# Right half of the last normalised activation turned by DMA transposes of 16-bit planes instead of by the tensor engine, before the PLE gate

A Trainium2 kernel in raw Bass, reviewed for correctness before it was run.

## The reference

~~~python
import jax, jax.numpy as jnp
from jax import lax
import numpy as np
D_MODEL = 2048
BATCH = 1
SEQ = 256
DEPTH = 1
N_HEADS_MLA = 8
Q_LORA = 512
KV_LORA = 256
MLA_NOPE = 128
MLA_ROPE = 64
MLA_V = 128
MLA_QK = MLA_NOPE + MLA_ROPE
DIL_GROUPS = ((128, 1), (512, 4), (2048, 16))
N_DIL_GROUPS = len(DIL_GROUPS)
N_HEADS_DIL = 8
DIL_HEAD = 128
DIL_ROT = DIL_HEAD // 4
ROPE_THETA = 500000.0
D_FF = 5632
PLE_DIM = 256
EPS = 1e-6
Q_BLOCK = 128
NEG = -1e30
OFF_CQ = 0
OFF_CKV = OFF_CQ + Q_LORA
OFF_KR = OFF_CKV + KV_LORA
OFF_DIL = OFF_KR + MLA_ROPE
DIL_QKV = N_DIL_GROUPS * 3 * N_HEADS_DIL * DIL_HEAD
OFF_GATE = OFF_DIL + DIL_QKV
N_BRANCH = 2
D_IN = OFF_GATE + N_BRANCH * D_MODEL
kernel_name = "hybrid_mla_dilated_gated_macaron"
def rmsnorm(x, g):
    xf = x.astype(jnp.float32)
    y = xf * lax.rsqrt(jnp.mean(xf * xf, axis=-1, keepdims=True) + EPS)
    return (y * g.astype(jnp.float32)).astype(x.dtype)
def rope(x, pos):
    rd = x.shape[-1]
    half = rd // 2
    inv = ROPE_THETA ** (-jnp.arange(half, dtype=jnp.float32) * 2.0 / rd)
    ang = pos.astype(jnp.float32)[..., None] * inv
    cos = jnp.cos(ang)[:, :, None, :]
    sin = jnp.sin(ang)[:, :, None, :]
    xf = x.astype(jnp.float32)
    x1, x2 = xf[..., :half], xf[..., half:]
    return jnp.concatenate([x1 * cos - x2 * sin, x2 * cos + x1 * sin], axis=-1).astype(x.dtype)
def swiglu(h, wg, wu, wd):
    return (jax.nn.silu(h @ wg) * (h @ wu)) @ wd
def causal_block_attention(q, k, v):
    B, S, H, Dq = q.shape
    nq = S // Q_BLOCK
    qb = q.reshape(B, nq, Q_BLOCK, H, Dq).transpose(1, 0, 2, 3, 4)
    starts = jnp.arange(nq, dtype=jnp.int32) * Q_BLOCK
    kpos = jnp.arange(S, dtype=jnp.int32)
    def one_block(args):
        qi, s0 = args
        sc = jnp.einsum('bqhd,bkhd->bhqk', qi, k).astype(jnp.float32)
        qpos = s0 + jnp.arange(Q_BLOCK, dtype=jnp.int32)
        mask = kpos[None, :] <= qpos[:, None]
        pr = jax.nn.softmax(jnp.where(mask[None, None], sc, NEG), axis=-1)
        return jnp.einsum('bhqk,bkhd->bqhd', pr.astype(v.dtype), v)
    out = lax.map(one_block, (qb, starts))
    return out.transpose(1, 0, 2, 3, 4).reshape(B, S, H, v.shape[-1])
def dilated_window_attention(q, k, v, dil, n):
    B, S, H, Dh = q.shape
    L = S // dil
    Lp = -(-L // n) * n
    nb = Lp // n
    def phase_major(t):
        t = t.reshape(B, L, dil, H, Dh).transpose(0, 2, 1, 3, 4)
        return jnp.pad(t, ((0, 0), (0, 0), (0, Lp - L), (0, 0), (0, 0)))
    def windows(t):
        t = jnp.pad(phase_major(t), ((0, 0), (0, 0), (n, 0), (0, 0), (0, 0)))
        t = t.reshape(B, dil, nb + 1, n, H, Dh)
        return jnp.concatenate([t[:, :, :-1], t[:, :, 1:]], axis=3)
    qb = phase_major(q).reshape(B, dil, nb, n, H, Dh)
    kw = windows(k)
    vw = windows(v)
    sc = jnp.einsum('brnqhc,brnkhc->brnhqk', qb, kw).astype(jnp.float32)
    i = jnp.arange(n)[:, None]
    j = jnp.arange(2 * n)[None, :]
    dist = i + n - j
    band = (dist >= 0) & (dist <= n)
    keyok = ((jnp.arange(nb)[:, None] - 1) * n + jnp.arange(2 * n)[None, :]) >= 0
    valid = (band[None] & keyok[:, None, :])[None, None, :, None]
    m = jnp.max(jnp.where(valid, sc, NEG), axis=-1)
    e = jnp.where(valid, jnp.exp(sc - m[..., None]), 0.0)
    l = jnp.sum(e, axis=-1)
    o = jnp.einsum('brnhqk,brnkhc->brnqhc', (e / l[..., None]).astype(v.dtype), vw)
    o = o.reshape(B, dil, Lp, H, Dh)[:, :, :L].transpose(0, 2, 1, 3, 4).reshape(B, S, H, Dh)
    def back(s):
        s = s.transpose(0, 1, 2, 4, 3).reshape(B, dil, Lp, H)[:, :, :L]
        return s.transpose(0, 2, 1, 3).reshape(B, S, H)
    return o, back(m), back(l)
def setup_inputs(seed: int = 0) -> dict:
    key = jax.random.key(seed)
    ks = jax.random.split(key, 32)
    f32 = jnp.float32
    def nrm(k, shape, fan):
        return jax.random.normal(k, shape, f32) * fan ** -0.5
    def gain(k, shape):
        return 1.0 + 0.1 * jax.random.normal(k, shape, f32)
    Dp = DEPTH
    return {
        "x": jax.random.normal(ks[0], (BATCH, SEQ, D_MODEL), f32),
        "p": jax.random.normal(ks[1], (DEPTH, BATCH, SEQ, PLE_DIM), f32),
        "positions": jnp.arange(SEQ, dtype=jnp.int32)[None, :]
        + jax.random.randint(ks[2], (BATCH, 1), 0, 4096, dtype=jnp.int32),
        "g_ffn1": gain(ks[3], (Dp, D_MODEL)),
        "w1_gate": nrm(ks[4], (Dp, D_MODEL, D_FF), D_MODEL),
        "w1_up": nrm(ks[5], (Dp, D_MODEL, D_FF), D_MODEL),
        "w1_down": nrm(ks[6], (Dp, D_FF, D_MODEL), D_FF),
        "g_mix": gain(ks[7], (Dp, D_MODEL)),
        "w_in": nrm(ks[8], (Dp, D_MODEL, D_IN), D_MODEL),
        "g_cq": gain(ks[9], (Dp, Q_LORA)),
        "w_uq": nrm(ks[10], (Dp, Q_LORA, N_HEADS_MLA * MLA_QK), Q_LORA),
        "g_ckv": gain(ks[11], (Dp, KV_LORA)),
        "w_ukv": nrm(ks[12], (Dp, KV_LORA, N_HEADS_MLA * (MLA_NOPE + MLA_V)), KV_LORA),
        "g_q_mla": gain(ks[13], (Dp, MLA_QK)),
        "g_k_mla": gain(ks[14], (Dp, MLA_QK)),
        "g_q_dil": gain(ks[15], (Dp, N_DIL_GROUPS, DIL_HEAD)),
        "g_k_dil": gain(ks[16], (Dp, N_DIL_GROUPS, DIL_HEAD)),
        "w_br_mla": nrm(ks[17], (Dp, N_HEADS_MLA * MLA_V, D_MODEL), N_HEADS_MLA * MLA_V),
        "w_br_dil": nrm(ks[18], (Dp, N_HEADS_DIL * DIL_HEAD, D_MODEL), N_HEADS_DIL * DIL_HEAD),
        "w_o": nrm(ks[19], (Dp, D_MODEL, D_MODEL), D_MODEL),
        "g_ffn2": gain(ks[20], (Dp, D_MODEL)),
        "w2_gate": nrm(ks[21], (Dp, D_MODEL, D_FF), D_MODEL),
        "w2_up": nrm(ks[22], (Dp, D_MODEL, D_FF), D_MODEL),
        "w2_down": nrm(ks[23], (Dp, D_FF, D_MODEL), D_FF),
        "g_ple": gain(ks[24], (Dp, D_MODEL)),
        "w_ple_gate": nrm(ks[25], (Dp, D_MODEL, D_MODEL), D_MODEL),
        "w_ple_proj": nrm(ks[26], (Dp, PLE_DIM, D_MODEL), PLE_DIM),
    }
def reference(x, p, positions, g_ffn1, w1_gate, w1_up, w1_down, g_mix, w_in, g_cq, w_uq,
              g_ckv, w_ukv, g_q_mla, g_k_mla, g_q_dil, g_k_dil, w_br_mla, w_br_dil, w_o,
              g_ffn2, w2_gate, w2_up, w2_down, g_ple, w_ple_gate, w_ple_proj):
    B, S, _ = x.shape
    scale_mla = MLA_QK ** -0.5
    scale_dil = DIL_HEAD ** -0.5
    for i in range(DEPTH):
        x = x + 0.5 * swiglu(rmsnorm(x, g_ffn1[i]), w1_gate[i], w1_up[i], w1_down[i])
        h = rmsnorm(x, g_mix[i])
        proj = h @ w_in[i]
        cq = rmsnorm(proj[..., OFF_CQ:OFF_CKV], g_cq[i])
        q = (cq @ w_uq[i]).reshape(B, S, N_HEADS_MLA, MLA_QK)
        ckv = rmsnorm(proj[..., OFF_CKV:OFF_KR], g_ckv[i])
        kv = (ckv @ w_ukv[i]).reshape(B, S, N_HEADS_MLA, MLA_NOPE + MLA_V)
        k_nope, v = kv[..., :MLA_NOPE], kv[..., MLA_NOPE:]
        k_rope = jnp.broadcast_to(proj[:, :, None, OFF_KR:OFF_DIL], (B, S, N_HEADS_MLA, MLA_ROPE))
        k = jnp.concatenate([k_nope, k_rope], axis=-1)
        q = rmsnorm(q, g_q_mla[i])
        k = rmsnorm(k, g_k_mla[i])
        q = jnp.concatenate([q[..., :MLA_NOPE], rope(q[..., MLA_NOPE:], positions)], axis=-1) * scale_mla
        k = jnp.concatenate([k[..., :MLA_NOPE], rope(k[..., MLA_NOPE:], positions)], axis=-1)
        o_mla = causal_block_attention(q, k, v).reshape(B, S, N_HEADS_MLA * MLA_V)
        dqkv = proj[..., OFF_DIL:OFF_GATE].reshape(B, S, N_DIL_GROUPS, 3, N_HEADS_DIL, DIL_HEAD)
        outs, ms, ls = [], [], []
        for g, (win, dil) in enumerate(DIL_GROUPS):
            qg = rmsnorm(dqkv[:, :, g, 0], g_q_dil[i, g])
            kg = rmsnorm(dqkv[:, :, g, 1], g_k_dil[i, g])
            vg = dqkv[:, :, g, 2]
            qg = jnp.concatenate([rope(qg[..., :DIL_ROT], positions), qg[..., DIL_ROT:]], axis=-1) * scale_dil
            kg = jnp.concatenate([rope(kg[..., :DIL_ROT], positions), kg[..., DIL_ROT:]], axis=-1)
            o, m, l = dilated_window_attention(qg, kg, vg, dil, win // dil)
            outs.append(o)
            ms.append(m)
            ls.append(l)
        m_all = jnp.stack(ms, axis=0)
        l_all = jnp.stack(ls, axis=0)
        wgt = l_all * jnp.exp(m_all - jnp.max(m_all, axis=0, keepdims=True))
        wgt = wgt / jnp.sum(wgt, axis=0, keepdims=True)
        o_dil = jnp.einsum('gbsh,gbshc->bshc', wgt.astype(x.dtype), jnp.stack(outs, axis=0))
        o_dil = o_dil.reshape(B, S, N_HEADS_DIL * DIL_HEAD)
        gates = jax.nn.sigmoid(proj[..., OFF_GATE:].reshape(B, S, N_BRANCH, D_MODEL))
        merged = gates[:, :, 0] * (o_mla @ w_br_mla[i]) + gates[:, :, 1] * (o_dil @ w_br_dil[i])
        x = x + merged @ w_o[i]
        x = x + 0.5 * swiglu(rmsnorm(x, g_ffn2[i]), w2_gate[i], w2_up[i], w2_down[i])
        ple_gate = jax.nn.sigmoid(rmsnorm(x, g_ple[i]) @ w_ple_gate[i])
        x = x + ple_gate * (p[i] @ w_ple_proj[i])
    return x
_drawn_inputs = setup_inputs
def setup_inputs(seed=0):
    import zlib
    import numpy as np
    out = dict(_drawn_inputs(seed))
    spreads = {}
    factors = {'g_cq': 6.361,
     'g_ckv': 4.235,
     'g_q_mla': 6.081,
     'g_k_mla': 6.695,
     'g_q_dil': 6.84,
     'g_k_dil': 7.211,
     'g_ple': 37.093,
     'g_ffn2': 3.411}
    for name, (base, spread) in spreads.items():
        noise = np.random.default_rng([zlib.crc32(name.encode()), seed]).standard_normal(out[name].shape)
        drawn = base * np.exp(spread * noise) if base else spread * noise
        out[name] = __import__('jax').numpy.asarray(drawn.astype(out[name].dtype))
    for name, factor in factors.items():
        out[name] = (out[name] * factor).astype(out[name].dtype)
    return out
~~~

## The kernel before

This version passed the check below.

Parts that the change does not touch are left out, as marked.

~~~python
from contextlib import ExitStack
import concourse.bass as bass
from concourse import mybir
ALU = mybir.AluOpType
ACT = mybir.ActivationFunctionType
AX_X = mybir.AxisListType.X
F32 = mybir.dt.float32
F32R = mybir.dt.float32r
BF16 = mybir.dt.bfloat16
I32 = mybir.dt.int32
U16 = mybir.dt.uint16
ds = bass.ds
P = 128
BANK = 512
SLOTS = 4
UNIT = 1024
EPS = 1e-6
PRIMED = 1
WARM = 6
ROUND = 1.5 * 2.0 ** 23
TWO_PI_1 = 6.28125
TWO_PI_2 = 0.0019340515136718750
TWO_PI_3 = 6.283185307179586 - TWO_PI_1 - TWO_PI_2
PI_DOWN = 3.1415925
# ... lines 25 to 36 left out
def hybrid_layer(nc, out, x, p, positions, g_ffn1, w1_gate, w1_up, w1_down, g_mix, w_in, g_cq, w_uq,
# ... lines 38 to 40 left out
    _, S, D = x.shape
    FF = w1_gate.shape[2]
    PLE = p.shape[3]
    LQ, LKV = g_cq.shape[1], g_ckv.shape[1]
    QK = g_q_mla.shape[1]
    GROUPS, HD = g_q_dil.shape[1:]
    NOPE = HD
    ROPE = QK - NOPE
    H = w_br_dil.shape[1] // HD
    ROT = HD // 4
    LAT = LQ + LKV + ROPE
    OFF_GATE = LAT + GROUPS * 3 * H * HD
    NF = inverse_frequencies.shape[1]
    T, KD, KF = S // P, D // P, FF // P
    HQ, HK = H * QK // 2, H * (NOPE + HD) // 2
    assert T == 2 and D == 2 * UNIT and H * HD == UNIT and NF == ROPE // 2 + ROT // 2
    SCALE_MLA, SCALE_DIL = QK ** -0.5, HD ** -0.5
    NG = LQ // P + LKV // P
    FFN_TURNS, FFN_BODY = FF // BANK, 2 * KD // 2
    MERGE_TURNS, MERGE_BODY = D // BANK, 2 * (KD // 2 + H // 2)
# ... lines 61 to 65 left out
    UNITS = sum(counts)
    DOWN_ORDER = (0, 1, 2, 11, 3, 4, 16, 5, 17, 6, 18, 7, 19, 8, 20, 9, 21, 10, 12, 13, 14, 15)
    DOWN_PAIRS = (11, 16, 17, 18, 19, 20, 21)
    LAST_FAST = 2 * DOWN_ORDER.index(DOWN_PAIRS[-1])
    EARLY_CHUNKS = 8
    assert sorted(DOWN_ORDER) == list(range(KF // 2))
    assert all(n % SLOTS == 0 for n in counts)
    with ExitStack() as ctx:
        def sem(name):
            return ctx.enter_context(nc.semaphore(name))
        def sb(name, shape, dt=F32):
            return ctx.enter_context(nc.sbuf_tensor(name, shape, dt))
        ps = ctx.enter_context(nc.psum_tensor("ps", [P, 8, BANK], F32))
# ... lines 79 to 90 left out
        KB = 1024
        front = -(-nc.sbuf_base // KB) * KB
        base = front + 96 * KB
        room = nc.sbuf_top - base
        def whole(name, where, shape, dt=F32):
            return nc.alloc_sbuf_tensor_at(name, shape, dt, offset=front + where)
        res = whole("res", 0, [P, T, D])
# ... lines 98 to 116 left out
        FH, FL = at("FH", 0, [P, 4, 3, P], F32R), at("FL", 6 * KB, [P, 4, 3, P], F32R)
        sums, ends = at("sums", 12 * KB, [P, 4, BANK]), at("ends", 20 * KB, [P, 4, BANK])
        TH, TL = at("TH", 28 * KB, [P, 4, BANK], F32R), at("TL", 36 * KB, [P, 4, BANK], F32R)
# ... lines 120 to 155 left out
        tok_T = [at(f"tok_T{t}", (88 + 4 * t) * KB, [P, 2, H, P], U16) for t in range(T)]
        ropeA, ropeB = (at(n, 96 * KB + 512 * j, [P, H, ROT // 2]) for j, n in enumerate(("ropeA", "ropeB")))
        prob_d, pT_d = at("prob_d", 88 * KB, [P, 2, 6 * P]), at("pT_d", 94 * KB, [P, 6 * P])
        sg_first = at("sg_first", 97 * KB, [P, T, BANK])
        od = at("od", 16 * KB, [P, H, 2, S], F32R)
        odh, odl = od[:, :, 0, :], od[:, :, 1, :]
        mTh, mTl = at("mTh", 48 * KB, [P, KD, S], F32R), at("mTl", 64 * KB, [P, KD, S], F32R)
        mR = at("mR", 64 * KB, [P, KD, S])
        mR_16 = mR[:, :, :].bitcast(U16).rearrange("p k (s b) -> p k s b", b=2)
        am = at("am", 80 * KB, [P, T, BANK])
        planes_m = at("planes_m", 80 * KB, [P, T, 2, BANK], U16)
        ends_m = at("ends_m", 84 * KB, [P, 4, BANK])
        TH_m, TL_m = at("TH_m", 32 * KB, [P, 4, BANK], F32R), at("TL_m", 40 * KB, [P, 4, BANK], F32R)
        sums_m = at("sums_m", 40 * KB, [P, 4, BANK])
        whole_m, forms_m = at("whole_m", 32 * KB, [P, 3, 2, S]), at("forms_m", 40 * KB, [P, 4, 3, P])
        FH_m = at("FH_m", 96 * KB, [P, 4, 3, P], F32R)
        FL_m = [at(f"FL_m{a}", where * KB, [P, 2, 3, P], F32R) for a, where in enumerate((60, 76))]
        sgp = at("sgp", 0, [P, T, UNIT])
        p_tok = at("p_tok", 16 * KB, [P, T, PLE])
        pTh, pTl = at("pTh", 18 * KB, [P, PLE // P, S], F32R), at("pTl", 20 * KB, [P, PLE // P, S], F32R)
        raw_in = [sem(f"raw_in{j}") for j in range(SLOTS)]
        hi_ready, lo_ready = sem("hi_ready"), sem("lo_ready")
        unit_done, first_hi = sem("unit_done"), sem("first_hi")
        x_first, x_in = sem("x_first"), [sem(f"x_in{j}") for j in range(4)]
        ident_in, row1_in, rows_in, consts_in, gains_in, p_in = (
            sem(n) for n in ("ident_in", "row1_in", "rows_in", "consts_in", "gains_in", "p_in"))
        ones_ready, gains_turned, gcol_ready, angles_ready, tables_ready = (
            sem(n) for n in ("ones_ready", "gains_turned", "gcol_ready", "angles_ready", "tables_ready"))
        ss_ready, var_ready, dev_ready, inv_ready = (sem(n) for n in ("ss_ready", "var_ready", "dev_ready", "inv_ready"))
        turned, tr_hi, tr_lo = sem("turned"), sem("tr_hi"), sem("tr_lo")
        left_apart, left_in, left_raw = sem("left_apart"), sem("left_in"), sem("left_raw")
        sig_ready, am_ready, a_raw, ah_ready, a_ready = (
            sem(n) for n in ("sig_ready", "am_ready", "a_raw", "ah_ready", "a_ready"))
        forms_raw, forms_hi, forms_ready, sums_ready, TH_ready, TL_ready, fast_done, p1_out, g1_free, ends_ready, ups_out, a_forms_raw, a_forms_hi, a_forms_ready, g1_out = (
            sem(n) for n in ("forms_raw", "forms_hi", "forms_ready", "sums_ready", "TH_ready", "TL_ready", "fast_done",
                             "p1_out", "g1_free", "ends_ready", "ups_out", "a_forms_raw", "a_forms_hi", "a_forms_ready", "g1_out"))
        planes_ready, planes_in = sem("planes_ready"), sem("planes_in")
        res_ready = sem("res_ready")
        lat_tok, lat_ss, lat_var, lat_dev, lat_ready = (
            sem(n) for n in ("lat_tok", "lat_ss", "lat_var", "lat_dev", "lat_ready"))
        uq_tok, ukv_tok, uq_tok_1, ukv_tok_1 = (sem(n) for n in ("uq_tok", "ukv_tok", "uq_tok_1", "ukv_tok_1"))
        mla_sq, mla_var, mla_dev, mla_inv, mla_scaled, q_rotated, mla_ready, mla_turned, rT_q, rT_k, nT_even, nT_odd = (
            sem(n) for n in ("mla_sq", "mla_var", "mla_dev", "mla_inv", "mla_scaled", "q_rotated", "mla_ready",
                             "mla_turned", "rT_q", "rT_k", "nT_even", "nT_odd"))
        dil_tok, dil_sq, dil_ss, dil_var, dil_dev, dil_ready, tok_apart, tok_in, dil_T, v_left, v_right = (
            sem(n) for n in ("dil_tok", "dil_sq", "dil_ss", "dil_var", "dil_dev", "dil_ready", "tok_apart", "tok_in",
                             "dil_T", "v_left", "v_right"))
        score_done, masked, exp_done, prob_ready, prob_turned, pT_ready, pv_done, o_hi, o_lo = (
            sem(n) for n in ("score_done", "masked", "exp_done", "prob_ready", "prob_turned", "pT_ready",
                             "pv_done", "o_hi", "o_lo"))
# ... lines 206 to 221 left out
        FAST_TURNS, FAST_PAIRS = range(1, FFN_TURNS - 1), (1, 3, 5)
# ... lines 223 to 225 left out
        TURN_FASTS = len(FAST_TURNS) * len(FAST_PAIRS)
        FFN_FASTS = TURN_FASTS + 2 * len(DOWN_PAIRS)
        MERGE_PAIRS, GATES = (2, 4, 6), 2 * (KD // 2)
        FASTS = FFN_FASTS + (MERGE_TURNS - 1) * len(MERGE_PAIRS)
# ... lines 230 to 245 left out
        CHUNK_HIGHS = (4, 5, 6, 8, 9, 10, 12, 13)
        LATE_FORMS, LATE_HIGHS, LATE_RESTS = (0, 6, 14), (2, 8, 16), (5, 10, 18)
# ... lines 248 to 258 left out
        LAST = [(0, 0, BANK, 4), (0, BANK, UNIT, 5), (1, 0, BANK, 6), (1, BANK, BANK + S, 7), (1, BANK + S, UNIT, 0)]
        PAIRS = [r * KD // 2 + (NG // 2 if r >= 2 else 0) for r in range(4)]
        C_PAIRS = PAIRS[1] + KD // 2
# ... lines 262 to 265 left out
        def _(sp):
            def wide(n, j, w, k, c0, width=UNIT, waits=1):
                sp.wait_ge(lo_ready, n + waits - SLOTS)
                sp.dma_start(raw[:, j % SLOTS, 0:width], w[0, k * P:(k + 1) * P, ds(c0, width)])\
                  .then_inc(raw_in[j % SLOTS], 16)
            def square(n, j, w, k, c0, waits=1):
                if waits and not (isinstance(n, int) and n < SLOTS):
                    sp.wait_ge(lo_ready, n + waits - SLOTS)
                sp.dma_start(raw[:, j % SLOTS, :].rearrange("p (k c) -> p k c", k=2),
                             w[0, k * P:(k + 2) * P, ds(c0, BANK)].rearrange("(k p) c -> p k c", p=P))\
# ... lines 276 to 281 left out
            def load_gains():
                r0 = 0
                for g in (g_mix, g_ffn2, g_ple, g_cq, g_ckv, g_q_mla[:, 0:NOPE], g_k_mla[:, 0:NOPE]):
                    n = g.shape[1] // P
                    sp.dma_start(grow_rest[r0:r0 + n, :], g[0].rearrange("(k p) -> k p", p=P)).then_inc(rows_in, 16)
                    r0 += n
            def load_tables():
                sp.dma_start(freq[:, :], inverse_frequencies[0].partition_broadcast(P)).then_inc(consts_in, 16)
                with nc.allow_non_contiguous_dma(reason="256 positions"):
                    sp.dma_start(pos_i[:, :], positions[0].rearrange("(t p) -> p t", p=P)).then_inc(consts_in, 16)
                for dst, src in ((gq_mla, g_q_mla[0]), (gk_mla, g_k_mla[0])):
                    sp.dma_start(dst[:, :], src.partition_broadcast(P)).then_inc(gains_in, 16)
                for dst, src in ((gq_dil, g_q_dil[0]), (gk_dil, g_k_dil[0])):
                    sp.dma_start(dst[:, :, :], src.partition_broadcast(P)).then_inc(gains_in, 16)
                sp.dma_start(m_mla[:, :], mla_masks).then_inc(gains_in, 16)
                sp.dma_start(m_dil[:, :, :], dil_masks.rearrange("p (g c) -> p g c", g=GROUPS)).then_inc(gains_in, 16)
            def turn_planes(src, landed):
                for t in range(T):
                    sp.dma_start_transpose(planes_T[:, :, :, t * P:(t + 1) * P].rearrange("p b k s -> p (b k) s"),
                                           src[:, t, :, :].rearrange("p b c -> p (b c)")).then_inc(landed, 16)
            def turn_left(r, t):
                sp.wait_ge(left_apart, T * (r - 1) + t + 1)
                if r != 2:
                    sp.wait_ge(fast_done, down_done(r, 18 + t))
                sp.dma_start_transpose(planes_rT[t][:, :, :, :].rearrange("p b k s -> p (b k) s"),
                                       planes_r[:, :, :].rearrange("p b c -> p (b c)")).then_inc(left_in, 16)
            def gate_up(u0, w_gate, w_up, f):
                for m in range(FFN_TURNS):
                    for v in range(FFN_BODY):
# ... lines 311 to 318 left out
                        if m and v == (FFN_BODY - 3 if m in FAST_TURNS else 10):
                            sp.wait_ge(planes_ready, f * FFN_TURNS + m)
                            turn_planes(planes, planes_in)
                        n = m * FFN_BODY + v
# ... lines 323 to 325 left out
            def down(u0, w, f):
                for half in range(2):
                    for i in range(KF):
                        if half == 0 and i == 9:
                            sp.wait_ge(planes_ready, (f + 1) * FFN_TURNS)
                            turn_planes(planes, planes_in)
                        if half == 1 and i in (26, 34):
# ... lines 333 to 339 left out
            def turn_heads(s, t):
                sp.wait_ge(tok_apart, 2 * s + t + 1)
                sp.dma_start_transpose(tok_T[t][:, :, :, :].rearrange("p b h s -> p (b h) s"),
                                       planes_t[:, :, :].rearrange("p b c -> p (b c)")).then_inc(tok_in, 16)
# ... lines 344 to 350 left out
            Q_COLS, K_COLS, V_COLS = (LAT + a * UNIT for a in range(3))
# ... lines 352 to 375 left out
            for i in range(1, MERGE_TURNS):
                for v in range(MERGE_BODY):
                    if v == 11:
                        sp.wait_ge(m_planes_ready, i)
                        turn_planes(planes_m, m_planes_in)
                    n = U_MERGE + i * MERGE_BODY + v
                    waits = 2 if fast_merge(n - SLOTS) and n % 2 == 0 else 1
                    if v < GATES:
                        square(n, v, w_in, v // 2 * 2, OFF_GATE + v % 2 * D + i * BANK, waits)
                    else:
                        square(n, v, w_br_mla if v < GATES + H // 2 else w_br_dil, (v - GATES) % (H // 2) * 2,
                               i * BANK, waits)
            for i in range(2):
                for k in range(KD):
                    if i == 0 and k == 9:
                        sp.wait_ge(m_planes_ready, MERGE_TURNS)
                        turn_planes(planes_m, m_planes_in)
                    if i == 1 and k in (10, 13):
                        turn_left(2, (10, 13).index(k))
                    wide(U_WO + i * KD + k, k, w_o, k, i * UNIT)
            gate_up(U_GU2, w2_gate, w2_up, 1)
            down(U_DOWN2, w2_down, 1)
            j = 0
            for h in range(2):
                for k in range(KD):
                    wide(U_PLE + j, j, w_ple_gate, k, h * UNIT)
                    j += 1
                for k in range(PLE // P):
                    wide(U_PLE + j, j, w_ple_proj, k, h * UNIT)
                    j += 1
            for t in range(T):
                sp.wait_ge(res_ready, PRIMED + 12 + t + 1)
                sp.dma_start(out[0, t * P:(t + 1) * P, 0:UNIT], res[:, t, 0:UNIT]).then_inc(out_done, 16)
            for n, (t, c0, c1, b) in enumerate(LAST):
                sp.wait_ge(out_ready, n + 1)
                sp.dma_start(out[0, t * P:(t + 1) * P, UNIT + c0:UNIT + c1], res[:, t, UNIT + c0:UNIT + c1])\
                  .then_inc(out_done, 16)
            sp.wait_ge(out_done, (T + len(LAST)) * 16)
        @block.gpsimd
        def _(pool):
            for s in (a_ready, res_ready, dil_T, dil_ready, m_ready, mprod_ready):
                pool.sem_inc(s, PRIMED)
            pool.memset(ones[:, :], 1.0).then_inc(ones_ready, 1)
        @block.tensor
        def _(pe):
# ... lines 421 to 461 left out
                pe.wait_ge(lo_ready, j + 1)
                for kk in range(2):
                    k = 2 * j + kk
                    for t in range(T):
                        mm = pe.matmul(ps[:, t, :], hTh[:, k, t * P:(t + 1) * P], wl[:, j, kk * BANK:(kk + 1) * BANK],
                                       start=False, stop=False)
                mm.then_inc(unit_done, 1)
            def turn(src, pairs, b0):
                for n, p in enumerate(pairs):
                    for s in range(2):
                        for t in range(T):
                            mm = pe.transpose(ps[:, b0 + n, s * S + t * P:s * S + (t + 1) * P],
                                              src[:, t, (2 * p + s) * P:(2 * p + s + 1) * P], ident[:, :])
                    mm.then_inc(turned, 1)
            LEFT, RIGHT = range(KD // 4), range(KD // 4, KD // 2)
            def entry(r, j):
                if j == 0 and r:
                    pe.wait_ge(tr_lo, 2 * PAIRS[r] + KD // 2)
                if j == (2 if r else 3):
                    if r == 0:
                        pe.wait_ge(x_in[2], 16)
                        pe.wait_ge(x_in[3], 16)
                        pe.wait_ge(tr_lo, KD // 2)
                    else:
                        pe.wait_ge(res_ready, PRIMED + 4 * r)
                    turn(res, RIGHT, 4)
            def gate_up(u0, f):
                r = 2 * f
                for j in range(KD // 2):
                    entry(r, j)
                    pe.wait_ge(tr_lo, 2 * PAIRS[r] + 2 * j + 2)
                    if f == 0 and j == KD // 2 - 1:
                        pe.wait_ge(rows_in, 16 * 7)
                        n = 3 * KD + NG + 2
                        pe.transpose(ps[:, 7, 0:n], grow_rest[:, :], ident[0:n, 0:n]).then_inc(gains_turned, 1)
                    if f == 0 and j < 2:
                        first_unit(j)
# ... lines 499 to 559 left out
            def down(u0, hi, lo, K, r, ready, blocks):
                chunks = 0
                for half in range(2):
                    for i in range(K):
                        k = place_in(K, i)
                        if half == 0 and k // 4 >= chunks:
                            chunks = k // 4 + 1
                            pe.wait_ge(ready, PRIMED + blocks + chunks)
                        if half == 1 and i == 0 and K == KF:
                            pe.wait_ge(g1_out, r - 1 + 1)
                        if half == 1 and i == (39 if K == KF else 6):
                            pe.wait_ge(res_ready, PRIMED + 4 * (r - 1) + 2)
                            if K == KF:
                                pe.wait_ge(g1_out, r - 1 + 2)
# ... lines 574 to 576 left out
                        elif i % 2 == 0:
# ... lines 578 to 580 left out
                            if q == 0 and half == 1:
                                pe.wait_ge(res_ready, PRIMED + 4 * (r - 1) + 2)
                            if half == 0:
                                pe.wait_ge(a_forms_ready, r // 2 * len(DOWN_PAIRS) + q + 1)
# ... lines 585 to 759 left out
            for i in range(1, MERGE_TURNS):
# ... lines 761 to 765 left out
                for p in range(KD // 2):
                    if p == MERGE_PAIRS[0]:
                        pe.wait_ge(m_forms_ready, 1)
                        pe.wait_ge(mprod_ready, PRIMED + 2 * i)
                    if p in MERGE_PAIRS:
                        q = MERGE_PAIRS.index(p)
# ... lines 772 to 788 left out
            for h in range(2):
                if h:
                    pe.wait_ge(psig_ready, 2)
                for k in range(KD):
                    if h == 0:
                        entry(3, k)
                        if k % 2 == 0:
                            pe.wait_ge(tr_lo, 2 * PAIRS[3] + k + 2)
                        if k == 10:
                            pe.wait_ge(p_in, 16)
                            pe.wait_ge(tr_lo, 2 * PAIRS[3] + KD)
                            for t in range(T):
                                for c in range(PLE // P):
# ... lines 802 to 826 left out
        def _(act):
# ... lines 828 to 843 left out
            def high(dst, g0, before, pairs, b0):
                for n, p in enumerate(pairs):
                    act.wait_ge(turned, turned_by_pe(before + p + 1))
                    for s in range(2):
                        k = 2 * p + s
                        act.activation(dst[:, k, :], ps[:, b0 + n, s * S:(s + 1) * S], ACT.Copy,
                                       scale=gcol[:, g0 + k:g0 + k + 1]).then_inc(tr_hi, 1)
            LEFT, RIGHT = range(KD // 4), range(KD // 4, KD // 2)
            def squares(r, half):
                for t in range(T):
                    if r == 0:
                        act.wait_ge(x_in[2 * half + 1], 16)
                        act.wait_ge(x_in[2 * half], 16)
                        act.wait_ge(x_first, 16)
                    else:
                        act.wait_ge(res_ready, PRIMED + 4 * (r - 1) + 2 * half + t + 1)
                    if 4 * r + 2 * half + t:
                        act.wait_ge(ss_ready, 4 * r + 2 * half + t)
                    c = 2 * half + t
                    act.activation(junk[:, :], res[:, t, half * UNIT:(half + 1) * UNIT], ACT.Square,
                                   accum_out=ssq[:, c:c + 1]).then_inc(ss_ready, 1)
            def entry(r, j):
                if r == 0 and j in (3, 4):
                    squares(r, j - 3)
                if r and j == 0:
                    squares(r, 1)
                if j == 1:
                    high(hTh, r * KD, PAIRS[r], RIGHT, 4)
                if j == (2 if r else 5):
                    root(var, dev, var_ready, r + 1, dev_ready)
            def gate_up(u0, f):
                for n in range(FFN_TURNS * FFN_BODY):
                    m, v = divmod(n, FFN_BODY)
                    target = n + SLOTS
                    if fast(target) and target % 2:
                        half_split(u0 + target, target)
                        sums_high(fasts(f, target // FFN_BODY, FAST_PAIRS.index(target % FFN_BODY // 2)), sums, TH)
                    else:
                        ahead(u0 + n, n)
                    if m == 0:
                        entry(2 * f, v)
                        if f == 0 and v == KD // 2 - 2:
                            act.wait_ge(gains_turned, 2)
                            act.activation(gcol[:, KD:], ps[:, 7, 0:3 * KD + NG + 2], ACT.Copy).then_inc(gcol_ready, 1)
                        if v == 12:
                            act.wait_ge(forms_raw, f + 1)
                            act.activation(FH[:, :, :, :], forms[:, :, :, :], ACT.Copy).then_inc(forms_hi, 1)
# ... lines 891 to 926 left out
            def silu(f, m, gates):
                if f + m:
                    act.wait_ge(am_ready, T * (f * FFN_TURNS + m))
                for t in range(T):
                    act.activation(sg[:, t, :], gates[t], ACT.Silu, scale=inv[:, t:t + 1]).then_inc(sig_ready, 1)
            def halves_apart(f, i):
                act.wait_ge(am_ready, T * (f * FFN_TURNS + i + 1))
# ... lines 934 to 967 left out
            def left_turned(r, K, k):
                for t in range(T):
                    if k == left_steps(K)[t]:
                        act.wait_ge(res_ready, PRIMED + 4 * (r - 1) + t + 1)
                        if t:
                            act.wait_ge(left_in, 16 * (T * (r - 1) + t))
                        elif r != 2:
                            act.wait_ge(fast_done, down_done(r, 17))
                        for b in range(2):
                            ins = act.activation(planes_r[:, b, :], res_16[:, t, 0:UNIT, b], ACT.Copy)
                        ins.then_inc(left_apart, 1)
                    if k == left_steps(K)[T + t]:
                        act.wait_ge(left_in, 16 * (T * (r - 1) + t + 1))
                        if t == 0 and r != 2:
                            act.wait_ge(fast_done, down_done(r, DOWN_PAIRS[-1]))
                        for b in range(2):
                            ins = act.activation(hR_16[:, :, 1, t * P:(t + 1) * P, b], planes_rT[t][:, b, :, :], ACT.Copy)
                        ins.then_inc(left_raw, 1)
            def left_high(r, p):
                act.wait_ge(left_raw, T * r)
                for k in (2 * p, 2 * p + 1):
                    act.activation(hTh[:, k, :], hR[:, k, 1, :], ACT.Copy,
                                   scale=gcol[:, r * KD + k:r * KD + k + 1]).then_inc(tr_hi, 1)
            def down(u0, K, r, last_turn, meanwhile=None):
                for half in range(2):
# ... lines 993 to 1101 left out
            for k in range(KD):
# ... lines 1103 to 1129 left out
                if k in (11, 13):
                    for h in range((k - 11) * 2, (k - 11) * 2 + 4, 2):
                        act.wait_ge(mla_turned, 2 + h + 1)
                        for a in range(2):
                            ins = act.activation(nT[:, h, a, :], ps[:, 4 + h % 4, a * S:(a + 1) * S], ACT.Copy,
                                                 scale=gcol[:, 4 * KD + NG + a:4 * KD + NG + a + 1])
                        ins.then_inc(nT_even, 1)
                if k == KD - 2:
                    exp(0, 0, prob_m, 1, SCALE_MLA)
            attention(0, prob_m, pT_m, omh, 1, SCALE_MLA, 5, 6, lambda u: ahead(U_QK + u, u))
            def evict(s, a):
                act.wait_ge(dil_T, PRIMED + 2 * s)
                for t in range(T):
                    act.activation(tok[:, t, :], banks(4 * a + 2 * t, UNIT), ACT.Copy, scale=inv[:, t:t + 1])\
# ... lines 1144 to 1158 left out
            def heads_apart(s, t):
                act.wait_ge(dil_ready, PRIMED + 2 * s + t + 1)
                for b in range(2):
                    ins = act.activation(planes_t[:, b, :], tok_16[:, t, :, b], ACT.Copy)
                ins.then_inc(tok_apart, 1)
            def heads_together(s, a, g, t):
                act.wait_ge(tok_in, 16 * (2 * s + t + 1))
                for b in range(2):
                    dst = (qT_16, kT_16)[a][:, :, ds(g, 1), t * P:(t + 1) * P, b].rearrange("p h a s -> p h (a s)")
                    ins = act.activation(dst, tok_T[t][:, b, :, :], ACT.Copy)
                ins.then_inc(dil_T, 1)
            evict(0, 0)
            for g in range(GROUPS - 1):
# ... lines 1172 to 1208 left out
            for j in range(KD, MERGE_BODY):
# ... lines 1210 to 1213 left out
                if j == MERGE_BODY - 4:
                    act.wait_ge(m_forms_raw, 1)
                    act.wait_ge(mprod_ready, PRIMED + 1)
                    act.activation(FH_m[:, :, :, :], forms_m[:, :, :, :], ACT.Copy).then_inc(m_forms_hi, 1)
            for i in range(1, MERGE_TURNS):
                for v in range(MERGE_BODY):
# ... lines 1220 to 1224 left out
                    else:
                        ahead(n, v)
                    if v in (2, 6, 7):
                        merged_turned(i - 1, (2, 6, 7).index(v))
                    if v == 2 * MERGE_PAIRS[-1] + 1:
                        act.wait_ge(fast_done, fasts_merge(n) + 1)
                        act.wait_ge(mprod_ready, PRIMED + 2 * i)
                        act.activation(ends_m[:, 0, :], ps[:, 4, :], ACT.Copy).then_inc(m_p1_out, 1)
                    if v == GATES + 1:
                        for a in range(2):
                            act.wait_ge(m_ends, 2 * (i - 1) + a + 1)
                            for t in range(T):
                                last = act.activation(ends_m[:, 2 * a + t, :], ends_m[:, 2 * a + t, :], ACT.Sigmoid,
                                                      scale=inv[:, t:t + 1])
                            last.then_inc(msig_ready, 1)
            down(U_WO, KD, 2, last_m)
            gate_up(U_GU2, 1)
            down(U_DOWN2, KF, 3, lambda k: last_a(1, k))
            act.wait_ge(unit_done, U_PLE)
            act.dma_start(p_tok[:, :, :], p[0, 0].rearrange("(t p) c -> p t c", p=P)).then_inc(p_in, 16)
            j = 0
            for h in range(2):
                for k in range(KD + PLE // P):
                    if U_PLE + j + SLOTS < UNITS:
                        ahead(U_PLE + j, j)
                    if h == 0:
                        entry(3, k)
                    if h == 0 and k == 10:
                        act.wait_ge(p_turned, 1)
                        act.activation(pTh[:, :, :], ps[:, 5, :].rearrange("p (k s) -> p k s", s=S), ACT.Copy).then_inc(p_hi, 1)
                    if k == KD - 1:
                        act.wait_ge(unit_done, U_PLE + j + 1)
                        if h == 0:
                            act.wait_ge(inv_ready, 4)
                        for t in range(T):
                            if h:
                                act.wait_ge(res_ready, PRIMED + 12 + t + 1)
                            act.activation(sgp[:, t, :], banks(2 * t, UNIT), ACT.Sigmoid, scale=inv[:, t:t + 1])\
                               .then_inc(psig_ready, 1)
                    j += 1
        @block.vector
        def _(dve):
            chain = Chain(dve, dve_step)
            def split(n, j):
                dve.wait_ge(hi_ready, n + 1)
                dve.tensor_tensor(wl[:, j % SLOTS, :], raw[:, j % SLOTS, :], wh[:, j % SLOTS, :].bitcast(F32),
                                  ALU.subtract).then_inc(lo_ready, 1)
            def ahead(n, j):
                split(n + SLOTS, j)
            def rsqrt(v, s, y, tmp, ready, count):
                dve.wait_ge(ready, count)
                chain(dve.reciprocal(y, s))
                chain(dve.scalar_tensor_tensor(out=tmp, in0=y, scalar=-0.5, in1=y, op0=ALU.mult, op1=ALU.mult))
                chain(dve.tensor_tensor(tmp, tmp, v, ALU.mult))
                return dve.scalar_tensor_tensor(out=y, in0=tmp, scalar=1.5, in1=y, op0=ALU.add, op1=ALU.mult)
            def rest(dst, hi, g0, before, pairs, b0):
                for n, p in enumerate(pairs):
                    dve.wait_ge(tr_hi, 2 * (before + p) + 2)
                    for s in range(2):
                        k = 2 * p + s
                        dve.scalar_tensor_tensor(out=dst[:, k, :], in0=ps[:, b0 + n, s * S:(s + 1) * S],
                                                 scalar=gcol[:, g0 + k:g0 + k + 1], in1=hi[:, k, :].bitcast(F32),
                                                 op0=ALU.mult, op1=ALU.subtract).then_inc(tr_lo, 1)
            LEFT, RIGHT = range(KD // 4), range(KD // 4, KD // 2)
            def entry(r, j):
                if j == 1:
                    rest(hTl, hTh, r * KD, PAIRS[r], RIGHT, 4)
                if j == (2 if r else 5):
                    dve.wait_ge(ss_ready, 4 * r + 4)
                    chain(dve.tensor_tensor(var, ssq[:, 0:2], ssq[:, 2:4], ALU.add))
                    dve.tensor_scalar(var, var, 1.0 / D, EPS, ALU.mult, ALU.add).then_inc(var_ready, 1)
                    rsqrt(var, dev, inv, nwt, dev_ready, r + 1).then_inc(inv_ready, 1)
                    dve.wait_ge(inv_ready, r + 1)
            def gate_up(u0, f):
                for n in range(FFN_TURNS * FFN_BODY):
                    m, v = divmod(n, FFN_BODY)
                    target = n + SLOTS
                    if m in FAST_TURNS and v == FFN_BODY - 1:
                        turn_ends(u0 + n + 1, m, f * len(FAST_TURNS))
                    if fast(target) and target % 2:
                        half_split(u0 + target, target)
                        sums_rest(fasts(f, target // FFN_BODY, FAST_PAIRS.index(target % FFN_BODY // 2)), sums, TH, TL)
                    else:
                        ahead(u0 + n, n)
                    if fast(target) and target % 2 == 0:
                        sums_of(u0 + target + 1, target % SLOTS,
# ... lines 1311 to 1327 left out
            def make_forms(f, step):
# ... lines 1329 to 1340 left out
                if step == 3:
                    dve.tensor_tensor(S4, A12, S2, ALU.subtract).then_inc(forms_raw, 1)
                if step == 4:
                    dve.wait_ge(forms_hi, f + 1)
                    dve.tensor_tensor(FL[:, :, :, :], forms[:, :, :, :], FH[:, :, :, :].bitcast(F32), ALU.subtract)\
                       .then_inc(forms_ready, 1)
            def half_split(n, j):
                s = j % SLOTS
                dve.wait_ge(hi_ready, n + 1)
                dve.tensor_tensor(wl[:, s, BANK:UNIT], raw[:, s, BANK:UNIT], wh[:, s, BANK:UNIT].bitcast(F32),
                                  ALU.subtract).then_inc(lo_ready, 1)
            def sums_of(n, s, count, dst, free, halves):
                if count:
# ... lines 1354 to 1356 left out
                B12_B22 = raw[:, s + 1, :].rearrange("p (a c) -> p a c", a=2)
                dve.tensor_tensor(dst[:, 0:2, :], B12_B22, B11_B12, ALU.subtract).then_inc(sums_ready, 1)
                dve.wait_ge(sums_ready, 2 * count + 1)
                chain(dve.tensor_tensor(dst[:, 2, :], raw[:, s + 1, BANK:UNIT], dst[:, 0, :], ALU.subtract))
                dve.tensor_tensor(dst[:, 3, :], raw[:, s, BANK:UNIT], dst[:, 2, :], ALU.subtract).then_inc(sums_ready, 1)
            def sums_rest(count, src, hi, dst):
                for a in range(2):
                    dve.wait_ge(TH_ready, 2 * count + a + 1)
                    dve.tensor_tensor(dst[:, 2 * a:2 * a + 2, :], src[:, 2 * a:2 * a + 2, :],
                                      hi[:, 2 * a:2 * a + 2, :].bitcast(F32), ALU.subtract).then_inc(TL_ready, 1)
            def first_ends(f, m):
                b1 = free_bank(m + 1)
# ... lines 1369 to 1391 left out
            def chunk_forms(f, i):
                for count, q, p in down_forms(2 * f + 1, i):
# ... lines 1394 to 1400 left out
                    chain(dve.tensor_tensor(S2, S1, A11, ALU.subtract))
                    dve.tensor_tensor(A21, A12, S2, ALU.subtract).then_inc(a_forms_raw, 1)
            def chunk_rest(f, i):
                for count, q, p in down_forms(2 * f + 1, i):
# ... lines 1405 to 1408 left out
                dve.tensor_tensor(aTl[:, 4 * i:4 * i + 4, :], aR[:, 4 * i:4 * i + 4, :],
                                  aTh[:, 4 * i:4 * i + 4, :].bitcast(F32), ALU.subtract).then_inc(a_ready, 1)
            def last_a(f, k):
                if k in LATE_FORMS:
# ... lines 1413 to 1664 left out
            FOLLOW_STEPS = 4 + T * 3
# ... lines 1666 to 1793 left out
_INS = ['x', 'p', 'positions', 'g_ffn1', 'w1_gate', 'w1_up', 'w1_down', 'g_mix', 'w_in', 'g_cq', 'w_uq',
        'g_ckv', 'w_ukv', 'g_q_mla', 'g_k_mla', 'g_q_dil', 'g_k_dil', 'w_br_mla', 'w_br_dil', 'w_o', 'g_ffn2',
        'w2_gate', 'w2_up', 'w2_down', 'g_ple', 'w_ple_gate', 'w_ple_proj']
def constants(np, bf16):
    P, NEG, THETA = 128, -1e30, 500000.0
# ... lines 1799 to 1813 left out
def kernel(**inputs):
# ... lines 1815 to 1821 left out
    aps = {name: nc.dram_tensor(f"in_{name}", a.shape, mybir.dt.from_np(a.dtype), kind="ExternalInput").ap()
           for name, a in arrays.items()}
    out = nc.dram_tensor("out_x", arrays["x"].shape, F32, kind="ExternalOutput").ap()
# ... lines 1825 to 1828 left out
~~~

## The change

The change takes the last eight 128-column blocks of the residual stream off the tensor engine for the final norm (r = 3). ScalarE splits each token half into two 16-bit planes, SP turns them with two DMA transposes, and ScalarE puts the planes together in place of `hTl`. ScalarE and VectorE then form `hTh` and `hTl` from that SBUF copy. The sum of squares and the inverse root move to steps 10 and 11, so the first eight PLE gate units can run on the left half while the right half is still being turned.

~~~diff
--- before.py
+++ after.py
@@ -170,8 +170,12 @@
         whole_m, forms_m = at("whole_m", 32 * KB, [P, 3, 2, S]), at("forms_m", 40 * KB, [P, 4, 3, P])
         FH_m = at("FH_m", 96 * KB, [P, 4, 3, P], F32R)
         FL_m = [at(f"FL_m{a}", where * KB, [P, 2, 3, P], F32R) for a, where in enumerate((60, 76))]
         sgp = at("sgp", 0, [P, T, UNIT])
+        planes_q = [at(f"planes_q{t}", (48 + 4 * t) * KB, [P, 2, UNIT], U16) for t in range(T)]
+        planes_qT = [at(f"planes_qT{t}", (56 + 4 * t) * KB, [P, 2, KD // 2, P], U16) for t in range(T)]
+        hQ = whole("hQ", 32 * KB, [P, KD // 2, 2, S])
+        hQ_16 = hQ[:, :, :, :].bitcast(U16).rearrange("p k a (s b) -> p k a s b", b=2)
         p_tok = at("p_tok", 16 * KB, [P, T, PLE])
         pTh, pTl = at("pTh", 18 * KB, [P, PLE // P, S], F32R), at("pTl", 20 * KB, [P, PLE // P, S], F32R)
         raw_in = [sem(f"raw_in{j}") for j in range(SLOTS)]
         hi_ready, lo_ready = sem("hi_ready"), sem("lo_ready")
@@ -183,8 +187,9 @@
             sem(n) for n in ("ones_ready", "gains_turned", "gcol_ready", "angles_ready", "tables_ready"))
         ss_ready, var_ready, dev_ready, inv_ready = (sem(n) for n in ("ss_ready", "var_ready", "dev_ready", "inv_ready"))
         turned, tr_hi, tr_lo = sem("turned"), sem("tr_hi"), sem("tr_lo")
         left_apart, left_in, left_raw = sem("left_apart"), sem("left_in"), sem("left_raw")
+        right_apart, right_in, right_raw = sem("right_apart"), sem("right_in"), sem("right_raw")
         sig_ready, am_ready, a_raw, ah_ready, a_ready = (
             sem(n) for n in ("sig_ready", "am_ready", "a_raw", "ah_ready", "a_ready"))
         forms_raw, forms_hi, forms_ready, sums_ready, TH_ready, TL_ready, fast_done, p1_out, g1_free, ends_ready, ups_out, a_forms_raw, a_forms_hi, a_forms_ready, g1_out = (
             sem(n) for n in ("forms_raw", "forms_hi", "forms_ready", "sums_ready", "TH_ready", "TL_ready", "fast_done",
@@ -397,8 +402,13 @@
             down(U_DOWN2, w2_down, 1)
             j = 0
             for h in range(2):
                 for k in range(KD):
+                    if j in (7, 8):
+                        t = j - 7
+                        sp.wait_ge(right_apart, t + 1)
+                        sp.dma_start_transpose(planes_qT[t][:, :, :, :].rearrange("p b k s -> p (b k) s"),
+                                               planes_q[t][:, :, :].rearrange("p b c -> p (b c)")).then_inc(right_in, 16)
                     wide(U_PLE + j, j, w_ple_gate, k, h * UNIT)
                     j += 1
                 for k in range(PLE // P):
                     wide(U_PLE + j, j, w_ple_proj, k, h * UNIT)
@@ -476,9 +486,9 @@
             LEFT, RIGHT = range(KD // 4), range(KD // 4, KD // 2)
             def entry(r, j):
                 if j == 0 and r:
                     pe.wait_ge(tr_lo, 2 * PAIRS[r] + KD // 2)
-                if j == (2 if r else 3):
+                if j == (2 if r else 3) and r < 3:
                     if r == 0:
                         pe.wait_ge(x_in[2], 16)
                         pe.wait_ge(x_in[3], 16)
                         pe.wait_ge(tr_lo, KD // 2)
@@ -861,16 +871,35 @@
                         act.wait_ge(ss_ready, 4 * r + 2 * half + t)
                     c = 2 * half + t
                     act.activation(junk[:, :], res[:, t, half * UNIT:(half + 1) * UNIT], ACT.Square,
                                    accum_out=ssq[:, c:c + 1]).then_inc(ss_ready, 1)
+            def right_apart_half(t):
+                act.wait_ge(res_ready, PRIMED + 4 * 2 + 2 + t + 1)
+                for b in range(2):
+                    ins = act.activation(planes_q[t][:, b, :], res_16[:, t, UNIT:D, b], ACT.Copy)
+                ins.then_inc(right_apart, 1)
+            def right_turned(j):
+                if j in (2, 3):
+                    t = j - 2
+                    act.wait_ge(right_in, 16 * (t + 1))
+                    for b in range(2):
+                        ins = act.activation(hQ_16[:, :, 1, t * P:(t + 1) * P, b], planes_qT[t][:, b, :, :], ACT.Copy)
+                    ins.then_inc(right_raw, 1)
+                if 4 <= j < 4 + KD // 4:
+                    act.wait_ge(right_raw, T)
+                    for k in (2 * j, 2 * j + 1):
+                        act.activation(hTh[:, k, :], hQ[:, k - KD // 2, 1, :], ACT.Copy,
+                                       scale=gcol[:, 3 * KD + k:3 * KD + k + 1]).then_inc(tr_hi, 1)
             def entry(r, j):
                 if r == 0 and j in (3, 4):
                     squares(r, j - 3)
-                if r and j == 0:
+                if r and j == (10 if r == 3 else 0):
                     squares(r, 1)
-                if j == 1:
+                if j == 1 and r < 3:
                     high(hTh, r * KD, PAIRS[r], RIGHT, 4)
-                if j == (2 if r else 5):
+                if r == 3:
+                    right_turned(j)
+                if j == (5, 2, 2, 11)[r]:
                     root(var, dev, var_ready, r + 1, dev_ready)
             def gate_up(u0, f):
                 for n in range(FFN_TURNS * FFN_BODY):
                     m, v = divmod(n, FFN_BODY)
@@ -1239,8 +1268,10 @@
                             last.then_inc(msig_ready, 1)
             down(U_WO, KD, 2, last_m)
             gate_up(U_GU2, 1)
             down(U_DOWN2, KF, 3, lambda k: last_a(1, k))
+            for t in range(T):
+                right_apart_half(t)
             act.wait_ge(unit_done, U_PLE)
             act.dma_start(p_tok[:, :, :], p[0, 0].rearrange("(t p) c -> p t c", p=P)).then_inc(p_in, 16)
             j = 0
             for h in range(2):
@@ -1285,12 +1316,21 @@
                         dve.scalar_tensor_tensor(out=dst[:, k, :], in0=ps[:, b0 + n, s * S:(s + 1) * S],
                                                  scalar=gcol[:, g0 + k:g0 + k + 1], in1=hi[:, k, :].bitcast(F32),
                                                  op0=ALU.mult, op1=ALU.subtract).then_inc(tr_lo, 1)
             LEFT, RIGHT = range(KD // 4), range(KD // 4, KD // 2)
+            def right_rest(j):
+                if 4 <= j < 4 + KD // 4:
+                    dve.wait_ge(tr_hi, 2 * (PAIRS[3] + j) + 2)
+                    for k in (2 * j, 2 * j + 1):
+                        dve.scalar_tensor_tensor(out=hTl[:, k, :], in0=hQ[:, k - KD // 2, 1, :],
+                                                 scalar=gcol[:, 3 * KD + k:3 * KD + k + 1], in1=hTh[:, k, :].bitcast(F32),
+                                                 op0=ALU.mult, op1=ALU.subtract).then_inc(tr_lo, 1)
             def entry(r, j):
-                if j == 1:
+                if j == 1 and r < 3:
                     rest(hTl, hTh, r * KD, PAIRS[r], RIGHT, 4)
-                if j == (2 if r else 5):
+                if r == 3:
+                    right_rest(j)
+                if j == (5, 2, 2, 11)[r]:
                     dve.wait_ge(ss_ready, 4 * r + 4)
                     chain(dve.tensor_tensor(var, ssq[:, 0:2], ssq[:, 2:4], ALU.add))
                     dve.tensor_scalar(var, var, 1.0 / D, EPS, ALU.mult, ALU.add).then_inc(var_ready, 1)
                     rsqrt(var, dev, inv, nwt, dev_ready, r + 1).then_inc(inv_ready, 1)
~~~

## The check

The check is the build for the chip, then a run in the instruction-level simulator with its race detector on. The run must end, and the outputs must be finite and agree with the reference within bounds. The ways it can end:

A. it passes
B. a data race: two accesses to the same memory (SBUF, PSUM or DRAM) that nothing orders, a PSUM bank conflict among them
C. a semaphore race: a wait that different increments can meet, or an increment or clear that is not ordered with a wait and can change what the wait sees
D. deadlock or hang: instructions wait on each other for ever, whether the build finds the cycle, the simulator stops, or the run times out
E. NaN or inf turns up in an output or on the way
F. wrong values: finite, but they differ from the reference by more than the check allows
G. a read of memory that was never written or still holds another tile's data, or an access out of bounds
H. the build refuses the kernel: no space, an operand or instruction that the hardware rules do not allow, or a check of the builder such as low-precision accumulation
I. the chip stops the program with an error

## The review, before the run

**New semaphore `right_in` (least trust).** SP issues two transposes, each with `.then_inc(right_in, 16)`. One comes before unit U_PLE+7 and one before U_PLE+8. SP's only waits between them are `right_apart >= 2` and, inside `wide(U_PLE + 7)`, `lo_ready >= U_PLE + 4`.

ScalarE runs both `right_apart_half` calls back to back and never looks at `right_in` between them. The planes have two buffers, `planes_q[0]` and `planes_q[1]`, so nothing makes the second transpose wait for the first to land. Both can therefore be in flight.

At step 2 ScalarE executes `act.wait_ge(right_in, 16 * (t + 1))` with t = 0, a wait for 16 of an eventual 32. Either transpose, or a mixture of both, can supply that 16. The Trainium skill's page "DMA: Bandwidth & Descriptors" says that DMAs on one queue do not complete in order, and that two DMAs in flight need separate semaphores. The wait for 32 at step 3 is sound, but the first read of `planes_qT[0]` is not.

The older left path differs. For t = 1, ScalarE waits `left_in >= 16 * (T * (r - 1) + 1)` before refilling the single `planes_r`, so its second transpose starts after the first has landed. `raw_in` and `x_in` use one semaphore per slot or load, and the visible wait on `rows_in` is for the whole count.

**Counts on the other semaphores.**
- `tr_hi`: steps 4 to 7 add two each on top of the eight left ones. `right_rest(4)` waits 2·PAIRS[3]+10, which ScalarE reaches at step 4.
- `tr_lo`: PE at k = 8 needs 2·PAIRS[3]+10, and at k = 10 it needs the full +16. VectorE gives both by step 7.
- `turned` loses four increments, but the later p transposes use `p_turned`.
- `(5, 2, 2, 11)[r]` keeps the old steps for r < 3. `ss_ready` reaches 16 after step 10 and `inv_ready` reaches 4 before the sigmoid at k = 15.

**Deadlock.** Units U_PLE+4 to +6 are issued before SP waits for `right_apart`. The highest of these needs `lo_ready` U_PLE+3, which belongs to the end of `down`. PE units k = 0 to 7 need only left columns, so ScalarE and VectorE can pass steps 2 to 7. `right_apart_half` now precedes `ahead(U_PLE, 0)`. That is safe as long as VectorE's right residual update lies inside its own `down`, which is not shown.

**Buffers.**
- `planes_q` and `planes_qT` fill 48 to 64 KB of the `at` region. ScalarE writes only after `res_ready` PRIMED+11+t, which needs PE's last down unit, so earlier PE reads there are over. PLE's `sgp`, `p_tok`, `pTh` and `pTl` end at 22 KB.
- `hQ` at 32 KB with index 1 of its pair dimension fits a `hT` laid out [k, hi/lo, s] from 16 KB, so `hQ[:, k - 8, 1]` is `hTl[:, k]`. The declaration is hidden, but `hR` is indexed the same way. ScalarE writes it after `act.wait_ge(unit_done, U_PLE)`, so gate_up's reads are finished. The in-place subtraction is elementwise.
- PSUM bank 5 is next written after `tr_lo` reaches +KD. That wait leads back through `right_raw`, `right_in` and `right_apart` to `res_ready` PRIMED+12, subject to the `right_in` doubt.
- `squares(3, 1)` still precedes the sigmoid that releases the final residual update. `junk` is written later than before, and its address is not shown.

**Shapes and numerics.** The transpose operands are [128, 16, 128] and [128, 2048] of U16, as in `turn_left`. Copying 16-bit integers through fp32 is exact. Every byte that is read back has been written.

Chances: A 0.24, B 0.07, C 0.58, D 0.05, E 0.01, F 0.02, G 0.01, H 0.02, I 0.00.

Forecast: C

## The result

The version failed with a semaphore race.

~~~text
SemaphoreRace: Activation (I-17683) waits for semaphore $135 right_in >= 16, which can be met by SP (I-1967) (incremented it to 16) and also by SP (I-1971) (incremented it to 32): on hardware the wait may pass after either.
~~~

## The repair

A later version passed the same check. Against the failing version:

~~~diff
--- before.py
+++ after.py
@@ -182,19 +182,20 @@
         unit_done, first_hi = sem("unit_done"), sem("first_hi")
         x_first, x_in = sem("x_first"), [sem(f"x_in{j}") for j in range(4)]
         ident_in, row1_in, rows_in, consts_in, gains_in, p_in = (
             sem(n) for n in ("ident_in", "row1_in", "rows_in", "consts_in", "gains_in", "p_in"))
         ones_ready, gains_turned, gcol_ready, angles_ready, tables_ready = (
             sem(n) for n in ("ones_ready", "gains_turned", "gcol_ready", "angles_ready", "tables_ready"))
         ss_ready, var_ready, dev_ready, inv_ready = (sem(n) for n in ("ss_ready", "var_ready", "dev_ready", "inv_ready"))
         turned, tr_hi, tr_lo = sem("turned"), sem("tr_hi"), sem("tr_lo")
         left_apart, left_in, left_raw = sem("left_apart"), sem("left_in"), sem("left_raw")
-        right_apart, right_in, right_raw = sem("right_apart"), sem("right_in"), sem("right_raw")
+        right_apart, right_raw = sem("right_apart"), sem("right_raw")
+        right_in = [sem(f"right_in{t}") for t in range(T)]
         sig_ready, am_ready, a_raw, ah_ready, a_ready = (
             sem(n) for n in ("sig_ready", "am_ready", "a_raw", "ah_ready", "a_ready"))
         forms_raw, forms_hi, forms_ready, sums_ready, TH_ready, TL_ready, fast_done, p1_out, g1_free, ends_ready, ups_out, a_forms_raw, a_forms_hi, a_forms_ready, g1_out = (
             sem(n) for n in ("forms_raw", "forms_hi", "forms_ready", "sums_ready", "TH_ready", "TL_ready", "fast_done",
                              "p1_out", "g1_free", "ends_ready", "ups_out", "a_forms_raw", "a_forms_hi", "a_forms_ready", "g1_out"))
         planes_ready, planes_in = sem("planes_ready"), sem("planes_in")
         res_ready = sem("res_ready")
         lat_tok, lat_ss, lat_var, lat_dev, lat_ready = (
             sem(n) for n in ("lat_tok", "lat_ss", "lat_var", "lat_dev", "lat_ready"))
@@ -401,19 +402,19 @@
             gate_up(U_GU2, w2_gate, w2_up, 1)
             down(U_DOWN2, w2_down, 1)
             j = 0
             for h in range(2):
                 for k in range(KD):
                     if j in (7, 8):
                         t = j - 7
                         sp.wait_ge(right_apart, t + 1)
                         sp.dma_start_transpose(planes_qT[t][:, :, :, :].rearrange("p b k s -> p (b k) s"),
-                                               planes_q[t][:, :, :].rearrange("p b c -> p (b c)")).then_inc(right_in, 16)
+                                               planes_q[t][:, :, :].rearrange("p b c -> p (b c)")).then_inc(right_in[t], 16)
                     wide(U_PLE + j, j, w_ple_gate, k, h * UNIT)
                     j += 1
                 for k in range(PLE // P):
                     wide(U_PLE + j, j, w_ple_proj, k, h * UNIT)
                     j += 1
             for t in range(T):
                 sp.wait_ge(res_ready, PRIMED + 12 + t + 1)
                 sp.dma_start(out[0, t * P:(t + 1) * P, 0:UNIT], res[:, t, 0:UNIT]).then_inc(out_done, 16)
             for n, (t, c0, c1, b) in enumerate(LAST):
@@ -874,19 +875,19 @@
                                    accum_out=ssq[:, c:c + 1]).then_inc(ss_ready, 1)
             def right_apart_half(t):
                 act.wait_ge(res_ready, PRIMED + 4 * 2 + 2 + t + 1)
                 for b in range(2):
                     ins = act.activation(planes_q[t][:, b, :], res_16[:, t, UNIT:D, b], ACT.Copy)
                 ins.then_inc(right_apart, 1)
             def right_turned(j):
                 if j in (2, 3):
                     t = j - 2
-                    act.wait_ge(right_in, 16 * (t + 1))
+                    act.wait_ge(right_in[t], 16)
                     for b in range(2):
                         ins = act.activation(hQ_16[:, :, 1, t * P:(t + 1) * P, b], planes_qT[t][:, b, :, :], ACT.Copy)
                     ins.then_inc(right_raw, 1)
                 if 4 <= j < 4 + KD // 4:
                     act.wait_ge(right_raw, T)
                     for k in (2 * j, 2 * j + 1):
                         act.activation(hTh[:, k, :], hQ[:, k - KD // 2, 1, :], ACT.Copy,
                                        scale=gcol[:, 3 * KD + k:3 * KD + k + 1]).then_inc(tr_hi, 1)
             def entry(r, j):
~~~

## Why

The fault is one semaphore shared by two DMAs that can be in flight together, with a wait that needs only the first. SP issues the two new transposes before units U_PLE+7 and U_PLE+8, and both end in `.then_inc(right_in, 16)`. ScalarE then waits `act.wait_ge(right_in, 16 * (t + 1))`: for 16 at step 2 and for 32 at step 3.

In code order SP does the following:

1. It waits `right_apart >= 1` and issues transpose 0.
2. It runs `wide(U_PLE + 7)`, which waits `lo_ready >= U_PLE + 4`.
3. It waits `right_apart >= 2` and issues transpose 1.

Neither wait between the two transposes depends on transpose 0 having landed. `lo_ready` of U_PLE+4 means that unit U_PLE+3 is split. ScalarE's PLE loop starts its own preparation at unit U_PLE+4 (`ahead(U_PLE + j, j)` with j = 0), so unit U_PLE+3 belongs to the steps before that loop and does not depend on its step 2; VectorE's PLE loop is not printed.

`right_apart` reaches 2 when both halves are in `planes_q`. ScalarE runs the two `right_apart_half` calls back to back, with no wait on `right_in`. Since `planes_q` has a buffer per token half, no reuse forces such a wait. Nothing, then, keeps transpose 1 from being issued, and from counting up, before ScalarE reaches step 2.

`right_in` is incremented by these two instructions only, to 16 and then to 32 in the simulated run. A wait for 16 holds after either, and the tool names both: SP (I-1967) to 16 and SP (I-1971) to 32. The wait it names, `right_in >= 16`, is the one with t = 0, at step 2. The step 3 wait for 32 needs the whole count and is not in the message.

The older left half uses the same expression form but is ordered. `planes_r` is a single buffer, so for t = 1 ScalarE waits `left_in >= 16 * (T * (r - 1) + t)` before refilling it. That refill raises `left_apart`, for which SP waits. The second left transpose is therefore issued only after the first has landed. The change gave the right half two buffers and no such wait, but kept the single counting semaphore.

The repair makes `right_in = [sem(f"right_in{t}") for t in range(T)]`. Each transpose increments `right_in[t]`, and ScalarE waits `act.wait_ge(right_in[t], 16)`. Each semaphore now gets exactly one increment of 16, so the wait can be met only when its own transpose has finished. This is a cure, and it still lets the two transposes overlap. Dropping `right_in` from the line that declares `right_apart` and `right_raw` is bookkeeping for the new list.

The repaired version differs only in these lines and passed the same check. The other new parts, namely the placement of `hQ`, the moved `squares` and `root`, and the missing `turned` increments, therefore caused no failure there.

Two other changes would also order the read: waiting for 32 at step 2, or letting SP wait for `right_in >= 16` before transpose 1. Both are not run. The message does not show whether the wait in the failing run really passed early, nor whether any output of it was wrong.

## On a chip

Yes, it can do harm: the Trainium skill's page "DMA: Bandwidth & Descriptors" says a DMA's 16 is a count of engines that finish independently, and reports stale partitions on trn2 when two DMAs in flight shared one semaphore. Here early increments of transpose 1 could complete the 16, and ScalarE would copy stale bytes of `planes_qT[0]` into `hQ`, giving wrong values with no error. That this pair of transposes would overlap so on a chip is an inference from that page and the code, not run.

## The review in hindsight

The review was right, and the tool's message matches its first section, on `right_in`. The deciding step was to list SP's waits between the two transposes (`right_apart >= 2` and `lo_ready >= U_PLE + 4`) and to see that neither follows from the first transfer landing. It then saw that ScalarE waits "for 16 of an eventual 32".

The comparison with the left path settled that the familiar form of the wait was no proof. There the single `planes_r` forces a wait on `left_in` between the two transposes, and here the two `planes_q` buffers do not. The review also rightly called the wait for 32 sound.

Its remaining suspicions were about `hQ`, the residual update behind `right_apart_half`, and `junk`. None of them caused a failure in the repaired version, which leaves those lines alone.

## What to carry to other kernels

When a change turns a single staging buffer into two, look for the wait that the single buffer forced. It may have been the only thing that kept two DMAs on one semaphore apart. For every wait on a DMA semaphore, list all increments that can have been issued by then: the wait is sound only if it needs all of them, or if the later DMA cannot be issued before the earlier ones have landed. Otherwise give each DMA in flight its own semaphore, because issue order on one queue does not order completion.
